# A change to a kernel

A Trainium2 kernel in Tile for eight cores. Each change is traced through the code before it is run; then its result is given, and at the end why.

## The inputs

From the reference program:

~~~python
D_MODEL = 1024
BATCH = 1
SEQ = 1024
DEPTH = 1
CHUNK = 64
QBLOCK = 128
MIX_WIDTH = D_MODEL
DIFF_HEADS = 4
DIFF_DH = 64
DIFF_VD = 2 * DIFF_DH
FOX_HEADS = 8
FOX_DH = 64
ROPE_THETA = 500000.0
ROPE_DIM = DIFF_DH // 4
D_FF = ((8 * D_MODEL // 3 + 255) // 256) * 256
EPS = 1e-5
NEG = -1e30
DIFF_QK_W = DIFF_HEADS * 2 * DIFF_DH
DIFF_V_W = DIFF_HEADS * DIFF_VD
FOX_W = FOX_HEADS * FOX_DH
PROJ_W = 2 * DIFF_QK_W + DIFF_V_W + 3 * FOX_W + FOX_HEADS
SPLITS = (DIFF_QK_W,
          2 * DIFF_QK_W,
          2 * DIFF_QK_W + DIFF_V_W,
          2 * DIFF_QK_W + DIFF_V_W + FOX_W,
          2 * DIFF_QK_W + DIFF_V_W + 2 * FOX_W,
          2 * DIFF_QK_W + DIFF_V_W + 3 * FOX_W)
MIX_WIDTH_2 = D_MODEL
CONV_A_WIDTH = D_MODEL // 4
CONV_A_K = 3
CONV_B_WIDTH = D_MODEL // 4
CONV_B_K = 31
SB_HEAD_DIM = 64
SB_HEADS = (MIX_WIDTH_2 - CONV_A_WIDTH - CONV_B_WIDTH) // SB_HEAD_DIM
SB_WIDTH = SB_HEADS * SB_HEAD_DIM
SB_BLOCK = 128
D_FF_2 = 4 * D_MODEL
def setup_float32(seed=0):
    out = dict(first_inputs(seed))
    for name, value in second_inputs(seed + 1).items():
        if name != "x":
            out[name + "_2"] = value
    return out
def setup_float32(seed=0):
    import zlib
    import numpy as np
    out = dict(_drawn_inputs(seed))
    spreads = {}
    factors = {'lam_q2': 2.773,
     'subln_g': 3.939,
     'norm2_g': 3.525,
     'g_attn_2': 3.025,
     'b_conv_b_2': 22.937,
     'ln_b_g_2': 64.0,
     'ln_b_b_2': 64.0,
     'g_ffn_2': 11.287,
     'g_final_2': 8.032}
    for name, (base, spread) in spreads.items():
        noise = np.random.default_rng([zlib.crc32(name.encode()), seed]).standard_normal(out[name].shape)
        drawn = base * np.exp(spread * noise) if base else spread * noise
        out[name] = __import__('jax').numpy.asarray(drawn.astype(out[name].dtype))
    for name, factor in factors.items():
        out[name] = (out[name] * factor).astype(out[name].dtype)
    return out
def setup_inputs():
    return {k: jnp.asarray(v).astype(jnp.bfloat16) for k, v in setup_float32(0).items()}
~~~

## The kernel

This version passes the check below. Parts that the changes do not touch are left out, as marked.

~~~python
import contextlib
import struct
import ml_dtypes
import numpy as np
import concourse.bass as bass
from concourse import mybir
AX = ("core_a", "core_b", "hbm")
A = mybir.AluOpType
F = mybir.ActivationFunctionType
BF = mybir.dt.bfloat16
F32 = mybir.dt.float32
HF = mybir.dt.float16
GROUPS = [list(range(8))]
NEG = -1e30
WARM0, WARM1, WARM2, WARM3, WARM4, WARM5 = 4, 12, 6, 6, 1, 1
def input_shard_spec():
    return {
        "x": (None, AX, None),
        "w_gate": (None, None, AX),
        "w_up": (None, None, AX),
        "w_down": (None, AX, None),
        "w_ff1_2": (None, None, AX),
        "w_ff2_2": (None, AX, None),
    }
# ... lines 25 to 47 left out
def _const_later():
    s2, s = np.arange(8)[:, None], np.arange(1024)[None, :]
    return np.where(s2 > s // 128, -1.0, 0.0).astype(np.float16)
# ... lines 51 to 67 left out
def kernel(tc, ins, outs):
    with contextlib.ExitStack() as st:
        st.enter_context(tc.manual_schedule())
        _kernel(tc, ins, outs, st)
def _kernel(tc, ins, outs, st):
# ... lines 73 to 84 left out
    def ps(shape=(128, 512), dt=F32):
        return pp.tile(list(shape), dt, name="ps", tag="ps")
    def fill(ap, word):
        return ap.bitcast(F32), struct.unpack("<f", struct.pack("<I", word))[0]
    hT1 = pool.tile([128, 8, 8, 128], HF, name="hT1")
    h2T = pool.tile([128, 2, 8, 8, 64], HF, name="h2T")
    rD = pool.tile([128, 8, 128], HF, name="rD")
    rF = pool.tile([128, 8, 64], HF, name="rF")
    rC = pool.tile([128, 8, 64], HF, name="rC")
    rO = pool.tile([128, 8, 64], HF, name="rO")
    rA = pool.tile([128, 2, 8, 64], F32, name="rA")
    h4T = h2T[:].rearrange("p a r c t -> p a (r c t)").bitcast(BF).rearrange("p a (r c t) -> p a r c t", r=8, c=8)
    x2T = hT1[:].rearrange("p r c t -> p (r c t)").bitcast(BF).rearrange("p (a r c t) -> p a r c t", a=2, r=8, c=8)
    rs = [pool.tile([128, 8, 512], BF, name="rs%d" % h) for h in range(2)]
    xs = s1.tile([128, 1024], BF, name="xs")
    for k, eng in enumerate((nc.sync, nc.scalar)):
        eng.dma_start(out=xs[:, 512 * k : 512 * k + 512], in_=ins["x"][0, :, 512 * k : 512 * k + 512])
    cb = pool.tile([128, 10 * 128 + 96], BF, name="cb")
# ... lines 103 to 109 left out
    eps1 = pool.tile([128, 4], F32, name="eps1")
# ... lines 111 to 114 left out
    warm = pool.tile([128, 1], F32, name="warm")
    nc.scalar.activation(warm[:], e5, F.Sqrt)
    prm = pool.tile([56, 128], BF, name="prm")
    def load_g(k):
        n = ("norm1_g", "norm2_g", "normf_g", "g_attn_2", "g_ffn_2", "g_final_2")[k]
        src = ins[n][:] if len(ins[n].shape) == 1 else ins[n][0]
        nc.sync.dma_start(out=prm[8 * k : 8 * k + 8, :], in_=src.rearrange("(c p) -> c p", p=128))
    rope = s1.tile([128, 2, 2, 512], HF, name="rope")
# ... lines 123 to 128 left out
    wqk = pool.tile([128, 8, 256], BF, name="wqk", tag="wqk")
    wv = pool.tile([128, 8, 193], BF, name="wv", tag="wv")
# ... lines 131 to 142 left out
    )
    def xchg(dst, src, sem, **kw):
        inc = cc.remote_dma_broadcast_einops(dst, src, remote_sem=cc.sems[sem], **kw)
        cc.wait_inc(cc.sems[sem], inc, acquire=[dst])
    QdT = s1.tile([128, 8, 2, 64], HF, name="QdT")
    KdT = s1.tile([128, 8, 2, 64], HF, name="KdT")
    QfT = s1.tile([128, 8, 2, 64], HF, name="QfT")
    KfT = s1.tile([128, 8, 2, 64], HF, name="KfT")
    V = s1.tile([128, 8, 194], HF, name="V")
    wcr = s1.tile([35, 32], BF, name="wcr")
# ... lines 153 to 159 left out
    pre = s1.tile([128, 8], F32, name="pre")
    nc.gpsimd.memset(pre[:, 0:1], 0.0)
    c3 = s1.tile([128, 8, 3], HF, name="c3")
    nc.gpsimd.memset(c3[:, :, 2], 1.0)
    def bc(c, n, k=8):
        return c.unsqueeze(2).to_broadcast([128, k, n])
    def warmup(n):
        if n:
            w = ps()
            for _ in range(n):
                nc.tensor.matmul(w[:], lhsT=ident, rhs=cb[:, 0:512], start=True, stop=True)
    identh = pool.tile([128, 128], HF, name="identh")
    gcol1 = pool.tile([128, 8], F32, name="gcol1")
    g1 = gcol1[:]
    sq0 = s1.tile([128, 1024], BF, name="sq0")
    ss0 = pool.tile([128, 2], F32, name="ss0")
# ... lines 176 to 180 left out
    r0 = pool.tile([128, 1], F32, name="r0")
# ... lines 182 to 185 left out
    hx = s1.tile([128, 1024], HF, name="hx")
# ... lines 187 to 193 left out
    for h in range(2):
        hs = wk.tile([128, 8, 64], HF, name="hs", tag="hs")
# ... lines 196 to 200 left out
    cf = pool.tile([128, 256], F32, name="cf")
    tri, onesf = cf[:, 0:128], cf[:, 128:256]
    rows = s1.tile([1, 128 + 768 + 256 + 8], BF, name="rows")
# ... lines 204 to 213 left out
    brow = pool.tile([1, 32], BF, name="brow")
# ... lines 215 to 219 left out
    xT = pool.tile([128, 8, 128], F32, name="xT", tag="xT")
# ... lines 221 to 225 left out
    def project(h):
# ... lines 227 to 229 left out
        ra = s1.tile([128, 512], HF, name="ra", tag="ra", bufs=2)
        rb = s1.tile([128, 512], HF, name="rb", tag="rb", bufs=2)
# ... lines 232 to 243 left out
    fgc = s1.tile([128, 8], F32, name="fgc")
    def vproj(j, lo, n):
        pv = ps((128, 4, 128))
        for i in range(4):
            for c in range(8):
                nc.tensor.matmul(
                    pv[:, i, 0:n], lhsT=hT1[:, 4 * j + i, c, :], rhs=wv[:, c, lo : lo + n], start=c == 0, stop=c == 7
                )
        r = slice(4 * j, 4 * j + 4)
        nc.vector.tensor_copy(fgc[:, r], pv[:, :, 64])
        nc.scalar.copy(V[:, r, 129:193], pv[:, :, 0:64])
    pvd = [None]
    def vdiff(b):
        if b % 4 == 0:
            pvd[0] = ps((128, 4, 128))
        pv = pvd[0]
        for c in range(8):
            nc.tensor.matmul(
                pv[:, b % 4, :], lhsT=hT1[:, b, c, :], rhs=wv[:, c, 0:128], start=c == 0, stop=c == 7
            )
        if b % 4 == 3:
            nc.scalar.copy(V[:, b - 3 : b + 1, 0:128], pv[:])
    class Att:
        def __init__(self, n, QT, KT, rows, mask, maskt, vlo, vn, osend):
            self.rows, self.mask, self.maskt, self.vlo, self.vn, self.osend = rows, mask, maskt, vlo, vn, osend
            self.Q, self.K = (t[:].rearrange("p r a t -> p (r a t)") for t in (QT, KT))
            self.mx = s1.tile([128, 8, 2], F32, name="mx" + n)
            self.nm = s1.tile([128, 8, 4], BF, name="nm" + n)
            self.PT = [s1.tile([128, 4 * g + 4, 512], HF, name="PT%d%s" % (g, n), tag="PT%d" % g) for g in range(2)]
# ... lines 273 to 285 left out
        def rowmax(self, g):
            r = slice(4 * g, 4 * g + 4)
            nc.vector.tensor_tensor(out=self.nm[:, r, 3], in0=self.mx[:, r, 0], in1=self.mx[:, r, g], op=A.min)
        def maxrow(self, g):
            pm = ps()
            w = self.rows
            for k in range(4):
                nc.tensor.matmul(
                    pm[0:w, k * 128 : k * 128 + 128], lhsT=self.nm[:, 4 * g + k, 4 - w : 4], rhs=ident, start=True, stop=True
                )
            nc.scalar.copy(self.Q[64 : 64 + w, g * 512 : g * 512 + 512], pm[0:w, :])
        def probs(self, g, kts):
            for kt in kts:
                t0, t1 = max(kt * 128, g * 512), g * 512 + 512
                diag = kt >= 4 * g
                p = ps()
                nc.tensor.matmul(
                    p[:, 0 : t1 - t0], lhsT=self.K[:, kt * 128 : kt * 128 + 128], rhs=self.Q[:, t0:t1], start=True, stop=not diag
                )
                if diag:
                    nc.tensor.matmul(p[:, 0:128], lhsT=ident, rhs=self.maskt, start=False, stop=True)
                nc.scalar.activation(self.PT[g][:, kt, t0 - g * 512 : 512], p[:, 0 : t1 - t0], F.Exp)
        def values(self, qt, on_act):
# ... lines 309 to 315 left out
            rd = s1.tile([128, 1], F32, name="rd", tag="rd", bufs=4)
            nc.vector.reciprocal(rd[:], o[:, vn : vn + 1])
            if on_act:
                nc.scalar.activation(self.osend[:, qt, :], o[:, 0:vn], F.Copy, scale=rd[:])
            else:
                nc.vector.tensor_scalar(out=self.osend[:, qt, :], in0=o[:, 0:vn], scalar1=rd[:], scalar2=None, op0=A.mult)
            return rd
    oD = s1.tile([128, 8, 128], HF, name="oD")
    oF = s1.tile([128, 8, 64], HF, name="oF")
# ... lines 325 to 328 left out
    onesr = pool.tile([1, 128], BF, name="onesr")
    nc.gpsimd.memset(onesr[:], 1.0)
    gcol = pool.tile([128, 48], F32, name="gcol")
    g2, gf, ga2, gff, gfin = (gcol[:, 8 * k : 8 * k + 8] for k in range(1, 6))
    gfa = pool.tile([128, 8], F32, name="gfa")
    lams = pool.tile([1, 4], F32, name="lams")
    lamb = pool.tile([128, 2], F32, name="lamb")
    neglam, negbf = lamb[:, 0:1], lamb[:, 1:2]
    project(0)
    lamt = s1.tile([1, 128], F32, name="lamt")
    nc.vector.tensor_copy(lams[:, 3:4], rows[:, 1152:1153])
    nc.vector.tensor_tensor(out=lamt[:], in0=rows[:, 896:1024], in1=rows[:, 1024:1152], op=A.mult)
    nc.vector.tensor_reduce(
        out=lams[:, 0:2], in_=lamt[:].rearrange("o (a b) -> o a b", a=2), op=A.add, axis=mybir.AxisListType.X
    )
    project(1)
# ... lines 345 to 348 left out
    wo = pool.tile([128, 8, 1024], BF, name="wo", tag="wo")
    wg = pool.tile([128, 8, 512], BF, name="wg", tag="wff1")
    wu = pool.tile([128, 8, 352], BF, name="wu")
    wd = pool.tile([128, 3, 1024], BF, name="wd")
# ... lines 353 to 361 left out
    sp = s1.tile([128, 8], F32, name="sp")
# ... lines 363 to 366 left out
    nc.vector.tensor_tensor_scan(
        out=pre[:, 1:8], data0=onesf[:, 0:7], data1=sp[:, 0:7], initial=0.0, op0=A.mult, op1=A.add
    )
    ad.scores(3)
# ... lines 371 to 381 left out
    for g in range(2):
        pk = ps()
        for k in range(4):
            nc.tensor.matmul(pk[0:3, k * 128 : k * 128 + 128], lhsT=c3[:, 4 * g + k, :], rhs=ident, start=True, stop=True)
        nc.scalar.copy(af.K[64:67, g * 512 : g * 512 + 512], pk[0:3, :])
    vdiff(2)
    ad.scores(6)
# ... lines 389 to 391 left out
    nc.vector.tensor_tensor(out=lams[:, 2:3], in0=lams[:, 1:2], in1=lams[:, 0:1], op=A.subtract)
    nc.vector.tensor_scalar(out=lams[:, 2:3], in0=lams[:, 2:3], scalar1=-0.2, scalar2=None, op0=A.add)
    vdiff(3)
    af.scores(0)
# ... lines 396 to 429 left out
    subg = pool.tile([128, 128], F32, name="subg")
# ... lines 431 to 438 left out
    od = pool.tile([128, 4, 128], F32, name="od")
    nc.vector.scalar_tensor_tensor(
        out=od[:], in0=rDv[:, :, 1, :], scalar=neglam, in1=rDv[:, :, 0, :], op0=A.mult, op1=A.add
    )
    sqd = pool.tile([128, 4, 128], F32, name="sqd")
    nc.vector.tensor_tensor(out=sqd[:], in0=od[:], in1=od[:], op=A.mult)
    ssd = pool.tile([128, 4], F32, name="ssd")
    nc.vector.tensor_reduce(out=ssd[:], in_=sqd[:], op=A.add, axis=mybir.AxisListType.X)
    nc.vector.tensor_scalar(out=ssd[:], in0=ssd[:], scalar1=1.0 / 128, scalar2=1e-5, op0=A.mult, op1=A.add)
    nc.gpsimd.tensor_tensor(out=ssd[:], in0=ssd[:], in1=mhalf.to_broadcast([128, 4]), op=A.pow)
    mix = pool.tile([128, 4, 128], HF, name="mix")
# ... lines 450 to 454 left out
    for h in range(4):
        nc.vector.scalar_tensor_tensor(
            out=mix[:, h, :], in0=od[:, h, :], scalar=ssd[:, h : h + 1], in1=subg[:], op0=A.mult, op1=A.mult
        )
    warmup(WARM0 + 2)
    wi2 = ins["w_in_2"][0].rearrange("(c p) n -> p c n", p=128)
    w2b = pool.tile([128, 8, 256], BF, name="w2b", tag="wqk")
    w2qk, w2c = w2b[:, :, 0:128], w2b[:, :, 128:256]
    w2v = pool.tile([128, 8, 193], BF, name="w2v", tag="wv")
# ... lines 464 to 471 left out
    def out_proj(w, first, second, between, after, ptag):
        mT = pool.tile([128, 8, 128], HF, name=ptag, tag=ptag)
        base, b2 = 0, 4
        pos = [[ps((128, 4, 64)) for q in range(2)] for h in range(2)]
        def part(h, b):
            for q in range(2):
                for m in range(4):
                    for k in range(b, b + 4):
                        nc.tensor.matmul(
                            pos[h][q][:, m, :], lhsT=w[:, k, (4 * q + m) * 128 : (4 * q + m) * 128 + 128],
                            rhs=mT[:, k, h * 64 : h * 64 + 64], start=k == base and m == 0, stop=k == b2 + 3 and m == 3,
                        )
                if b == b2:
                    after(h, q, pos[h][q])
        def turn(aps, b):
            pt = ps((128, 4, 128), HF)
            for k, ap in enumerate(aps):
                nc.tensor.transpose(pt[:, k, :], ap, identh)
            nc.vector.tensor_copy(mT[:, b : b + 4], pt[:])
        turn(first, base)
        warmup(2)
        part(0, base)
        if between is None:
            part(1, base)
            turn(second, b2)
        else:
            turn(second, b2)
            between(0)
            part(1, base)
        part(0, b2)
        if between is not None:
            between(1)
        part(1, b2)
    def squares(v, tag="sqh"):
        sq = wk.tile([128, 8, 64], BF, name="sqh", tag=tag)
        nc.scalar.activation(sq[:], v, F.Square)
        return sq
    def colsum(sq, w=None):
        pn = ps()
        for c in range(8):
            nc.tensor.matmul(pn[:, 0:64], lhsT=ones_d if w is None else w[:, c, :], rhs=sq[:, c, :], start=c == 0, stop=c == 7)
        return pn
    def rstd_of(src, eps=None):
        r = wk.tile([128, 64], F32, name="rstd", tag="rstd", bufs=4)
        if eps is None:
            nc.scalar.activation(r[:], src, F.Sqrt)
        else:
            nc.scalar.activation(r[:], src, F.Sqrt, bias=eps)
        nc.vector.reciprocal(r[:], r[:])
        return r
    def scaled(v, g):
        xg = wk.tile([128, 8, 64], F32, name="xg", tag="xg")
        nc.vector.tensor_tensor(out=xg[:], in0=v, in1=bc(g, 64), op=A.mult)
        return xg
    def times(xg, r, dst):
        nc.vector.tensor_tensor(out=dst, in0=xg[:], in1=r[:].unsqueeze(1).to_broadcast([128, 8, 64]), op=A.mult)
    def halves(x):
        return [x[:, :, h * 64 : h * 64 + 64] for h in range(2)]
    x1T = pool.tile([128, 8, 128], F32, name="x1T", tag="x1T")
    part1 = []
    def finish1(h, q, po):
        cr = slice(4 * q, 4 * q + 4)
        xs_, rs_ = x1T[:, cr, h * 64 : h * 64 + 64], xT[:, cr, h * 64 : h * 64 + 64]
        if q == 0:
            part1.append((
                wk.tile([128, 8, 64], BF, name="xb", tag="hs"), wk.tile([128, 8, 64], BF, name="sqh", tag="sqh")
            ))
        xb, sq = part1[h]
        nc.vector.tensor_tensor(out=xb[:, cr], in0=po[:], in1=rs_, op=A.add)
        nc.scalar.activation(sq[:, cr], xb[:, cr], F.Square)
        if h == 0:
            gather_half(xb, 0, q, 4 if q == 0 else 29)
        elif q == 1:
            xchg(rA[:, 0], rstd_of(colsum(part1[0][1])[:, 0:64], e5)[:], 25, repeat="R p f -> S p R f")
            gather_half(xb, 1, None, 5)
        nc.vector.tensor_tensor(out=xs_, in0=po[:], in1=rs_, op=A.add)
    def gather_half(xb, h, q, sem):
        cr = slice(0, 8) if q is None else slice(4 * q, 4 * q + 4)
        xchg(
            h4T[:, h, :, cr, :].rearrange("p r c t -> p r (c t)"), xb[:, cr].rearrange("p c t -> p (c t)"), sem,
            repeat="R p f -> S p R f",
        )
    def rstd1():
        xchg(rA[:, 1], rstd_of(colsum(part1[1][1])[:, 0:64], e5)[:], 26, repeat="R p f -> S p R f")
    bcr = pool.tile([128, 544], F32, name="bcr")
    wcr4 = pool.tile([35, 4, 32], BF, name="wcr4")
    wct = pool.tile([128, 35], F32, name="wct")
    def between1(step):
# ... lines 560 to 567 left out
        nc.tensor.matmul(pb[:], lhsT=onesr[:], rhs=rows[:, 384:896], start=True, stop=True)
        nc.scalar.copy(bcr[:, 0:512], pb[:])
        pb = ps()
        nc.tensor.matmul(pb[:, 0:32], lhsT=onesr[:], rhs=brow[:], start=True, stop=True)
        nc.scalar.copy(bcr[:, 512:544], pb[:, 0:32])
        pw = ps((128, 1024), BF)
        nc.tensor.transpose(pw[:, 0:35], wcr4[:].rearrange("p a b -> p (a b)"), ident[0:35, 0:35])
# ... lines 575 to 582 left out
    s1c.close()
    warmup(3)
    lngb = pool.tile([128, 512], F32, name="lngb")
    gf2 = pool.tile([128, 8], F32, name="gf2")
    gw = pool.tile([128, 8, 128], HF, name="gw")
    wcf = pool.tile([128, 9], F32, name="wcf")
    wB = pool.tile([128, 8, 32], BF, name="wB")
    wA = pool.tile([96, 32], BF, name="wA")
# ... lines 591 to 607 left out
    def pieces(h):
        return ((0, 6), (6, 8)) if h else ((0, 4), (4, 8))
    def down(fp, w, act, ks, h, sem, hooks):
        snd = [
            fp.tile([128, 8, b - a, 64], BF, name="snd%d_%d" % (h, q), tag="snd%d_%d" % (h, q), bufs=1)
            for q, (a, b) in enumerate(pieces(h))
        ]
        pds = {}
        nk = len(ks)
        early = 9 // (nk - 1) + 1
        def part(m, klo, khi):
            if m not in pds:
                pds[m] = ps()
            for k in range(klo, khi):
                kn = ks[k]
                nc.tensor.matmul(
                    pds[m][:], lhsT=w[0:kn, k, m * 128 : m * 128 + 128], rhs=act[0:kn, k, :], start=k == 0, stop=k == nk - 1
                )
        for m in range(early):
            part(m, 0, nk - 1)
        for m in range(8):
            part(m, nk - 1 if m < early else 0, nk)
            q = 0 if m < pieces(h)[0][1] else 1
            a, b = pieces(h)[q]
            dst, src = snd[q][:, :, m - a, :], pds[m][:].rearrange("p (r t) -> p r t", r=8)
            if m % 2 or h:
                nc.scalar.copy(dst, src)
            else:
                nc.vector.tensor_copy(dst, src)
            if m == b - 1:
                xchg(
                    rs[h][:, :, 64 * a : 64 * b], snd[q][:].rearrange("p s m t -> p s (m t)"), sem + q,
                    rearrange="R p S f -> S p R f",
                )
            if m in hooks:
                hooks[m]()
    def reduce_pe(h, resT, dst, then):
        xb = wk.tile([128, 8, 64], BF, name="xb", tag="hs")
        for a, b in pieces(h):
            pr = ps((128, b - a, 64))
            for r in range(8):
                nc.tensor.matmul(pr[:], lhsT=ident, rhs=rs[h][:, r, 64 * a : 64 * b], start=r == 0, stop=r == 7)
            res = resT[:, a:b, h * 64 : h * 64 + 64]
            nc.vector.tensor_tensor(out=xb[:, a:b], in0=pr[:], in1=res, op=A.add)
            then(xb, a, b)
            nc.vector.tensor_tensor(out=dst[:, a:b], in0=pr[:], in1=res, op=A.add)
    class ReduceSteps:
        def __init__(self, h, resT, dst, r2=None, split=512):
            self.h, self.resT, self.dst, self.r2, self.split = h, resT, dst, r2, split
            self.tmp = None
        def steps(self, lo, hi):
            d = self.dst.rearrange("p m t -> p (m t)")
            n = self.split
            for eng, a, b in ((nc.vector, 0, n), (nc.gpsimd, n, 512)):
                if a == b:
                    continue
                for r in range(lo, hi):
                    if r < 7:
                        first = rs[self.h][:, 0, a:b] if r == 0 else d[:, a:b]
                        eng.tensor_tensor(out=d[:, a:b], in0=first, in1=rs[self.h][:, r + 1, a:b], op=A.add)
            if hi == 8:
                if self.r2 is not None:
                    nc.vector.tensor_tensor(
                        out=self.dst, in0=self.dst, in1=self.r2[:].unsqueeze(1).to_broadcast([128, 8, 64]), op=A.mult
                    )
                nc.vector.tensor_tensor(
                    out=self.dst, in0=self.dst, in1=self.resT[:, :, self.h * 64 : self.h * 64 + 64], op=A.add
                )
    x2n = pool.tile([128, 8, 128], F32, name="x2n")
    x2h = [wk.tile([128, 8, 64], F32, name="x2h%d" % h, tag="x2h") for h in range(2)]
    mid = [{}, {}]
    def mid_a(h, xb, a=0, b=8):
        if a == 0:
            mid[h]["sq"] = wk.tile([128, 8, 64], BF, name="sqh", tag="sqh")
        nc.scalar.activation(mid[h]["sq"][:, a:b], xb[:, a:b], F.Square)
        xchg(
            x2T[:, h, :, a:b, :].rearrange("p r c t -> p r (c t)"), xb[:, a:b].rearrange("p c t -> p (c t)"),
            31 if h and b == 8 else 10 + h, repeat="R p f -> S p R f",
        )
    def mid_0():
        xb = wk.tile([128, 8, 64], BF, name="xb", tag="hs")
        nc.vector.tensor_copy(xb[:], x2h[0][:])
        mid_a(0, xb)
    def mid_b(h):
        sq = mid[h]["sq"]
        mid[h]["p1"], mid[h]["p2"] = colsum(sq), colsum(sq, gw)
    def mid_c(h):
        p1, p2 = mid[h]["p1"], mid[h]["p2"]
        u = wk.tile([128, 64], F32, name="u", tag="u")
        nc.vector.tensor_scalar(out=u[:], in0=p1[:, 0:64], scalar1=1e-6, scalar2=1e-11, op0=A.mult, op1=A.add)
        nc.vector.tensor_tensor(out=u[:], in0=u[:], in1=p2[:, 0:64], op=A.add)
        xchg(rA[:, h], rstd_of(u[:])[:], 27 + h, repeat="R p f -> S p R f")
        r1 = wk.tile([128, 64], F32, name="rstd", tag="rstd", bufs=4)
        nc.scalar.activation(r1[:], p1[:, 0:64], F.Sqrt, bias=e5)
        nc.vector.reciprocal(r1[:], r1[:])
        mid[h]["r1"] = r1
    def mid_d(h):
        r1 = mid[h]["r1"]
        xg = wk.tile([128, 8, 64], F32, name="xg", tag="xg")
        nc.gpsimd.tensor_tensor(out=xg[:], in0=x2h[h][:], in1=bc(gf, 64), op=A.mult)
        nc.gpsimd.tensor_tensor(
            out=x2n[:, :, h * 64 : h * 64 + 64], in0=xg[:], in1=r1[:].unsqueeze(1).to_broadcast([128, 8, 64]), op=A.mult
        )
    gfa8 = pool.tile([128, 8], F32, name="gfa8")
    def scale_w2():
        for c in range(8):
            nc.gpsimd.tensor_scalar(
                out=w2qk[:, c, 0:64], in0=w2qk[:, c, 0:64], scalar1=gfa8[:, c : c + 1], scalar2=None, op0=A.mult
            )
            nc.gpsimd.tensor_scalar(
                out=w2b[:, c, 64:256], in0=w2b[:, c, 64:256], scalar1=gfa[:, c : c + 1], scalar2=None, op0=A.mult
            )
            nc.gpsimd.tensor_scalar(
                out=w2v[:, c, 0:96], in0=w2v[:, c, 0:96], scalar1=gfa[:, c : c + 1], scalar2=None, op0=A.mult
            )
    def scale_wf1():
        for c in range(8):
            nc.vector.tensor_scalar(
                out=wf1[:, c, :], in0=wf1[:, c, :], scalar1=gff[:, c : c + 1], scalar2=None, op0=A.mult
            )
    fpc = contextlib.ExitStack()
    fp = fpc.enter_context(tc.sbuf_pool(name="fp", bufs=2, reuse_waits="tile"))
    red0 = ReduceSteps(0, x1T, x2h[0][:], None, 320)
    for h in range(2):
        act = fp.tile([128, 4, 512], BF, name="act", tag="act")
        for m, mm in enumerate((128, 128, 96)):
            pg, pu = ps(), ps()
            halved = h == 0 and m == 0
            for lo, hi in ((0, 4), (4, 8)) if halved else ((0, 8),):
                for po, w in ((pg, wg), (pu, wu)):
                    for c in range(lo, hi):
                        nc.tensor.matmul(
                            po[0:mm], lhsT=w[:, c, m * 128 : m * 128 + mm], rhs=h4T[:, h, :, c, :], start=c == 0, stop=c == 7
                        )
            if halved:
                rstd1()
            sg = fp.tile([128, 512], F32, name="sg", tag="sg")
            um = fp.tile([128, 512], F32, name="um", tag="um", bufs=1)
            rr = rA[0:mm, h].rearrange("p r t -> p (r t)")
            nc.vector.tensor_tensor(out=sg[0:mm], in0=pg[0:mm], in1=rr, op=A.mult)
            nc.scalar.activation(sg[0:mm], sg[0:mm], F.Silu)
            nc.vector.tensor_tensor(out=um[0:mm], in0=pu[0:mm], in1=rr, op=A.mult)
            nc.vector.tensor_tensor(out=act[0:mm, m, :], in0=sg[0:mm], in1=um[0:mm], op=A.mult)
            if h == 0 and m == 0:
                later_parameters()
                nc.vector.tensor_scalar(out=gfa8[:], in0=gfa[:], scalar1=0.125, scalar2=None, op0=A.mult)
                scale_w2()
            if h == 0 and m == 1:
                wo2 = pool.tile([128, 8, 1024], BF, name="wo2", tag="wo")
                wf2 = pool.tile([128, 4, 1024], BF, name="wf2")
                for t in (wo2, wf2):
                    nc.vector.memset(t[0:1, 0, 0:1], 0.0)
                nc.sync.dma_start(out=wo2[:], in_=ins["w_out_2"][0].rearrange("(c p) n -> p c n", p=128))
                nc.sync.dma_start(out=wf2[:], in_=ins["w_ff2_2"][0].rearrange("(c p) n -> p c n", p=128))
            if h == 1 and m:
                red0.steps(4 * m - 4, 4 * m)
            if h == 1 and m == 2:
                wf1 = pool.tile([128, 8, 512], BF, name="wf1", tag="wff1")
                nc.sync.dma_start(out=wf1[:], in_=ins["w_ff1_2"][0].rearrange("(c p) n -> p c n", p=128))
        if h == 0:
            down(fp, wd, act, (128, 128, 96), h, 6, {})
        else:
            down(
                fp, wd, act, (128, 128, 96), h, 8,
                {1: mid_0, 3: scale_wf1, 5: lambda: mid_b(0), 7: lambda: mid_c(0)},
            )
# ... lines 774 to 776 left out
    Q2T = s3.tile([128, 8, 2, 64], HF, name="Q2T")
    K2T = s3.tile([128, 8, 2, 64], HF, name="K2T")
    us = s3.tile([96, 1026], HF, name="us")
    bs = s3.tile([128, 1056], HF, name="bs")
    u0 = s3.tile([32, 8, 2, 64], HF, name="u0")
    ga0 = s3.tile([32, 8, 2, 64], HF, name="ga0")
    th = s3.tile([32, 8, 2, 64], F32, name="th")
    r2A = s3.tile([32, 8, 64], F32, name="r2A")
    vT = s3.tile([96, 8, 2, 64], HF, name="vT")
# ... lines 786 to 788 left out
    def rows2(ap):
        return ap.rearrange("p (r t) -> p r t", r=8)
    def proj_qk(h):
        pq = ps()
        for c in range(8):
            nc.tensor.matmul(pq[:], lhsT=w2qk[:, c, :], rhs=x2T[:, h, :, c, :], start=c == 0, stop=c == 7)
        for t, b0 in ((Q2T, 0), (K2T, 64)):
            nc.vector.tensor_tensor(out=t[0:64, :, h, :], in0=rows2(pq[b0 : b0 + 64]), in1=rA[b0 : b0 + 64, h], op=A.mult)
    def proj(ref, w, n, h, lo, hi):
        if lo == 0:
            ref[h] = ps()
        for c in range(lo, hi):
            nc.tensor.matmul(
                ref[h][0:n], lhsT=w[:, c, 0:n], rhs=x2T[:, h, :, c, :], start=c == 0, stop=c == 7
            )
    def proj_c(h, lo, hi):
        proj(pcs, w2c, 128, h, lo, hi)
    def proj_v(h, lo, hi):
        proj(pvs, w2v, 96, h, lo, hi)
        if hi == 8:
            nc.vector.tensor_tensor(out=vT[:, :, h, :], in0=rows2(pvs[h][0:96]), in1=rA[0:96, h], op=A.mult)
    def gate(h):
        nc.vector.tensor_tensor(out=th[:, :, h, :], in0=rows2(pcs[h][96:128]), in1=rA[96:128, h], op=A.mult)
        nc.scalar.activation(th[:, :, h, :], th[:, :, h, :], F.Tanh, scale=0.5)
    def gated(h):
        g = ga0[:, :, h, :]
        nc.vector.tensor_tensor(out=g, in0=rows2(pcs[h][64:96]), in1=rA[64:96, h], op=A.mult)
        nc.vector.scalar_tensor_tensor(out=g, in0=th[:, :, h, :], scalar=1.0, in1=g, op0=A.add, op1=A.mult)
    def square_r(h):
        nc.gpsimd.tensor_tensor(out=r2A[:], in0=rA[0:32, h], in1=rA[0:32, h], op=A.mult)
    def evac_c(h):
        pcx = pcs[h]
        ac = s3.tile([32, 512], F32, name="ac", tag="ac")
        nc.vector.tensor_tensor(out=rows2(ac[:]), in0=rows2(pcx[0:32]), in1=r2A[:], op=A.mult)
        nc.vector.tensor_tensor(out=u0[:, :, h, :], in0=rows2(pcx[32:64]), in1=rows2(ac[:]), op=A.mult)
    proj_c(0, 0, 4)
    reduce_pe(1, x1T, x2h[1][:], lambda xb, a, b: mid_a(1, xb, a, b))
    for t in (Q2T, K2T):
        nc.gpsimd.memset(*fill(t[64:128].rearrange("p r a t -> p (r a t)"), 0))
# ... lines 828 to 845 left out
    V2 = s3.tile([128, 8, 96], HF, name="V2")
    def turn_v():
        pv = ps((128, 8, 128), HF)
        vf = vT[:].rearrange("p r a t -> p (r a t)")
        for r in range(8):
            nc.tensor.transpose(pv[:, r, 0:96], vf[:, r * 128 : r * 128 + 128], identh[0:96, 0:96])
        nc.vector.tensor_copy(V2[:], pv[:, :, 0:96])
    Q2f = Q2T[:].rearrange("p r a t -> p (r a t)")
    K2f = K2T[:].rearrange("p r a t -> p (r a t)")
    Lt = [s3.tile([128, 4 * g + 4, 512], HF, name="Lt%d" % g) for g in range(2)]
    aT = [s3.tile([128, 4 * g + 4, 512], HF, name="aT%d" % g) for g in range(2)]
    def zmat(p, g, sb, stop):
        t0, t1 = max(sb * 128, g * 512), g * 512 + 512
        diag = sb >= 4 * g
        nc.tensor.matmul(
            p[:, 0 : t1 - t0], lhsT=K2f[:, sb * 128 : sb * 128 + 128], rhs=Q2f[:, t0:t1], start=True, stop=stop and not diag
        )
        if diag:
            nc.tensor.matmul(p[:, 0:128], lhsT=ident, rhs=mask_s, start=False, stop=stop)
        return t0, t1
    def softplus(g, sbs):
        for sb in sbs:
            p = ps()
            t0, t1 = zmat(p, g, sb, True)
            nc.scalar.activation(Lt[g][:, sb, t0 - g * 512 : 512], p[:, 0 : t1 - t0], F.Softplus)
    def suffixes(g):
        pz = ps()
        for sb in range(4 * g + 4):
            t0 = max(sb * 128, g * 512) - g * 512
            nc.tensor.matmul(
                pz[0:8, t0:512], lhsT=hot[:, sb, :], rhs=Lt[g][:, sb, t0:512], start=sb == 0, stop=sb == 4 * g + 3
            )
        hi, lo = (Q2f[b0 : b0 + 8, g * 512 : g * 512 + 512] for b0 in (64, 96))
        nc.vector.tensor_scalar(out=hi, in0=pz[0:8, :], scalar1=60000.0, scalar2=None, op0=A.min)
        nc.vector.scalar_tensor_tensor(out=lo, in0=pz[0:8, :], scalar=60000.0, in1=hi, op0=A.min, op1=A.subtract)
    def weights(g, sbs):
        for sb in sbs:
            p = ps()
            t0, t1 = zmat(p, g, sb, False)
            nc.tensor.matmul(p[:, 0 : t1 - t0], lhsT=neg_u, rhs=Lt[g][:, sb, t0 - g * 512 : 512], start=False, stop=True)
            nc.scalar.activation(aT[g][:, sb, t0 - g * 512 : 512], p[:, 0 : t1 - t0], F.Exp)
    cs = s3.tile([128, 8, 64], HF, name="cs")
    def conv_b(j):
        for i in range(4):
            t0 = (4 * j + i) * 128
            for k in range(8):
                nc.tensor.matmul(
                    pcvs[j][:, i, 32:64], lhsT=bs[:, t0 + 4 * k : t0 + 4 * k + 128], rhs=wB[:, k, :],
                    start=k == 0, stop=k == 7,
                )
    oS = s3.tile([128, 8, 64], HF, name="oS")
    def values2(j):
        po = ps((128, 2, 256))
        for i in range(2):
            tb = 2 * j + i
            for sb in range(tb + 1):
                nc.tensor.matmul(
                    po[:, i, 0:64], lhsT=aT[tb // 4][:, sb, (tb % 4) * 128 : (tb % 4) * 128 + 128], rhs=V2[:, sb, 0:64],
                    start=sb == 0, stop=sb == tb,
                )
        (nc.scalar.copy if j > 1 else nc.vector.tensor_copy)(oS[:, 2 * j : 2 * j + 2, :], po[:, :, 0:64])
    u0f = u0[:].rearrange("p r a t -> p (r a t)")
    ga0f = ga0[:].rearrange("p r a t -> p (r a t)")
# ... lines 909 to 918 left out
    for i in range(4):
        (nc.gpsimd if i % 2 else nc.vector).tensor_copy(bs[32 * i : 32 * i + 32, 30 - i : 1054 - i], ga0f)
    evac_c(1)
    suffixes(0)
    softplus(1, range(4, 8))
    for k in range(3):
        (nc.vector if k == 2 else nc.gpsimd).tensor_copy(us[32 * k : 32 * k + 32, 2 - k : 1026 - k], u0f)
    turn_v()
    pcvs = [ps((128, 4, 128)) for j in range(2)]
# ... lines 928 to 930 left out
    for j in range(2):
# ... lines 932 to 934 left out
        nc.vector.tensor_tensor(
            out=cs[:, 4 * j : 4 * j + 4, 32:64], in0=pcvs[j][:, :, 32:64],
            in1=bcr[:, 512:544].unsqueeze(1).to_broadcast([128, 4, 32]), op=A.add,
        )
        nc.vector.tensor_tensor(
# ... lines 940 to 945 left out
    gb = pool.tile([128, 256], F32, name="gb")
    gbv = gb[:].rearrange("p (r c) -> p r c", r=8)
    bst = pool.tile([128, 6], F32, name="bst")
    nc.vector.bn_stats(out=bst[:], in_=rC[:, :, 32:64])
    mv = pool.tile([128, 2], F32, name="mv")
    nc.vector.bn_aggr(out=mv[:], in_=bst[:])
    rl = pool.tile([128, 1], F32, name="rl")
    nc.vector.tensor_scalar(out=rl[:], in0=mv[:, 1:2], scalar1=1e-5, scalar2=None, op0=A.add)
    nc.gpsimd.tensor_tensor(out=rl[:], in0=rl[:], in1=mhalf, op=A.pow)
    nc.vector.tensor_scalar(
        out=gbv, in0=rC[:, :, 32:64], scalar1=mv[:, 0:1], scalar2=rl[:], op0=A.subtract, op1=A.mult
    )
    nc.vector.tensor_tensor(out=gb[:], in0=gb[:], in1=lngb[:, 0:256], op=A.mult)
    nc.vector.tensor_tensor(out=gb[:], in0=gb[:], in1=lngb[:, 256:512], op=A.add)
    tb_ = pool.tile([128, 256], F32, name="tb_")
    mix2 = pool.tile([128, 512], HF, name="mix2")
    nc.gpsimd.tensor_copy(mix2[:, 0:256].rearrange("p (r c) -> p r c", r=8), rC[:, :, 0:32])
    nc.scalar.activation(tb_[:], gb[:], F.Tanh)
    for j in range(4):
        values2(j)
    nc.vector.scalar_tensor_tensor(out=mix2[:, 256:512], in0=tb_[:], scalar=1.0, in1=gb[:], op0=A.add, op1=A.mult)
    xchg(rO[:], oS[:], 13, rearrange="R p S f -> S p R f")
    s3c.close()
    late = st.enter_context(tc.sbuf_pool(name="late", bufs=1, reuse_waits="tile"))
    warmup(WARM5)
    x3p = late.tile([128, 2, 8, 64], F32, name="x3p")
    part3, sq3 = [], []
    ms2 = late.tile([128, 2, 64], F32, name="ms2")
    dg = late.tile([128, 8, 128], BF, name="dg")
    x3T = pool.tile([128, 8, 128], F32, name="x3T", tag="xT")
    def finish2(h, q, po):
        cr = slice(4 * q, 4 * q + 4)
        xs_, rs_ = x3T[:, cr, h * 64 : h * 64 + 64], x2n[:, cr, h * 64 : h * 64 + 64]
        if q == 0:
            part3.append(wk.tile([128, 8, 64], BF, name="xb", tag="hs"))
            sq3.append(wk.tile([128, 8, 64], BF, name="sqh", tag="sqh"))
        xb = part3[h]
        nc.vector.tensor_tensor(out=xb[:, cr], in0=po[:], in1=rs_, op=A.add)
        if h == 0:
            gather_half(xb, 0, q, 14 if q == 0 else 30)
        elif q == 1:
            gather_half(xb, 1, None, 15)
        nc.vector.tensor_tensor(out=xs_, in0=po[:], in1=rs_, op=A.add)
        nc.scalar.activation(sq3[h][:, cr], xs_, F.Square)
        if h and q:
            nc.scalar.activation(warm[:], e5, F.Sqrt)
    def means2():
        xs_ = halves(x3T)
        sums = [colsum(sq) for sq in sq3]
        for h in range(2):
            ms = late.tile([128, 64], F32, name="ms_%d" % h)
            nc.vector.tensor_scalar(out=ms[:], in0=sums[h][:, 0:64], scalar1=1e-6, scalar2=None, op0=A.add)
            nc.vector.scalar_tensor_tensor(out=ms2[:, h, :], in0=ms[:], scalar=1e-6, in1=ms[:], op0=A.mult, op1=A.mult)
            nc.gpsimd.tensor_tensor(
                out=x3p[:, h], in0=xs_[h], in1=ms[:].unsqueeze(1).to_broadcast([128, 8, 64]), op=A.mult
            )
        for c in range(8):
            nc.vector.tensor_scalar(out=dg[:, c, :], in0=ident, scalar1=gfin[:, c : c + 1], scalar2=None, op0=A.mult)
# ... lines 1004 to 1007 left out
    )
    warmup(WARM2)
    outv = out[0].rearrange("(r t) d -> t r d", t=128)
    class Unit:
        def __init__(self, h, t0, n, y_all, sem, parts):
            self.h, self.t0, self.n, self.y_all, self.sem, self.parts = h, t0, n, y_all, sem, parts
            self.w = late.tile([128, 8, n], BF, name="w%d" % sem)
            self.sq = late.tile([128, 8, n], BF, name="sq%d" % sem)
            self.py = None
        def x3(self, a, b):
            return x3p[:, self.h, a:b, self.t0 : self.t0 + self.n]
        def squares(self, a, b):
            nc.scalar.activation(self.sq[:, a:b], self.w[:, a:b], F.Square)
        def reduce(self, a, b, base):
            self.pr = ps((128, b - a, self.n))
            for r in range(8):
                nc.tensor.matmul(
                    self.pr[:], lhsT=ident, rhs=rs[1][:, r, base + a * self.n : base + b * self.n], start=r == 0, stop=r == 7
                )
            nc.vector.tensor_tensor(out=self.w[:, a:b], in0=self.pr[:], in1=self.x3(a, b), op=A.add)
            self.squares(a, b)
        def transpose(self, a, b):
            if a == 0:
                self.py = [ps() for k in range(2)]
            for c in range(a, b):
                nc.tensor.matmul(
                    self.py[c // 4][0 : self.n, (c % 4) * 128 : (c % 4) * 128 + 128], lhsT=self.w[:, c, :], rhs=dg[:, c, :],
                    start=True, stop=True,
                )
        def norm(self):
            n = self.n
            pn = ps()
            nc.tensor.matmul(
                pn[0:n, 0:1], lhsT=ms2[0:1, self.h, self.t0 : self.t0 + n], rhs=onesf[0:1, 0:1], start=True, stop=False
            )
            for c in range(8):
                nc.tensor.matmul(pn[0:n, 0:1], lhsT=self.sq[:, c, :], rhs=ones_d[:, 0:1], start=False, stop=c == 7)
            self.r = late.tile([n, 1], F32, name="r%d" % self.sem)
            nc.scalar.activation(self.r[:], pn[0:n, 0:1], F.Sqrt)
            nc.vector.reciprocal(self.r[:], self.r[:])
        def gather(self):
            n = self.n
            y = late.tile([n, 1024], BF, name="y%d" % self.sem)
            nc.vector.tensor_scalar(out=y[:, 0:512], in0=self.py[0][0:n, :], scalar1=self.r[:], scalar2=None, op0=A.mult)
            nc.scalar.activation(y[:, 512:1024], self.py[1][0:n, :], F.Copy, scale=self.r[:])
            for q in range(self.parts):
                c = slice(q * 1024 // self.parts, (q + 1) * 1024 // self.parts)
                xchg(self.y_all[:, :, c], y[:, c], self.sem + q, repeat="R p f -> S p R f")
        def store(self):
            t = self.t0 + 64 * self.h
            for q in range(self.parts):
                c = slice(q * 1024 // self.parts, (q + 1) * 1024 // self.parts)
                nc.sync.dma_start(out=outv[t : t + self.n, :, c], in_=self.y_all[:, :, c])
    units = [
        Unit(0, 0, 64, hT1[0:64].rearrange("p a b c -> p (a b c)").bitcast(BF).rearrange("p (r d) -> p r d", r=8), 18, 1),
        Unit(1, 0, 32, h2T[0:32].rearrange("p a b c d -> p (a b c d)").bitcast(BF).rearrange("p (r d) -> p r d", r=8), 19, 1),
        Unit(1, 32, 32, h2T[32:64].rearrange("p a b c d -> p (a b c d)").bitcast(BF).rearrange("p (r d) -> p r d", r=8), 20, 2),
    ]
    fpc = contextlib.ExitStack()
    fp = fpc.enter_context(tc.sbuf_pool(name="fp2", bufs=2, reuse_waits="tile"))
    acc0 = x1T[:].rearrange("p c t -> p (c t)")[:, 0:512]
    def reduce0(eng, a, b):
        w0, x0 = (v.rearrange("p m t -> p (m t)") for v in (units[0].w[:], x3p[:, 0]))
        for r in range(8):
            first = x0[:, a:b] if r == 0 else acc0[:, a:b]
            dst = w0 if r == 7 else acc0
            eng.tensor_tensor(out=dst[:, a:b], in0=first, in1=rs[0][:, r, a:b], op=A.add)
    for h in range(2):
        act = fp.tile([128, 4, 512], BF, name="act", tag="act")
        pgs = {}
        def gate2(m, lo, hi):
            if lo == 0:
                pgs[m] = ps()
            for c in range(lo, hi):
                nc.tensor.matmul(
                    pgs[m][:], lhsT=wf1[:, c, m * 128 : m * 128 + 128], rhs=h4T[:, h, :, c, :], start=c == 0, stop=c == 7
                )
        if h == 0:
            for lo, hi in ((0, 4), (4, 8)):
                for m in range(2):
                    gate2(m, lo, hi)
        for m in range(4):
            if m not in pgs:
                gate2(m, 0, 8)
            pg = pgs[m]
            if h == 0 and m == 0:
                means2()
            rl_ = fp.tile([128, 512], F32, name="rl_", tag="sg")
            nc.scalar.activation(rl_[:], pg[:], F.Relu)
            if h == 1 and m < 3:
                nc.scalar.activation(act[:, m, :], rl_[:], F.Square)
            else:
                nc.vector.tensor_tensor(out=act[:, m, :], in0=rl_[:], in1=rl_[:], op=A.mult)
            if h == 1 and m == 0:
                reduce0(nc.vector, 0, 256)
                reduce0(nc.gpsimd, 384, 512)
                reduce0(nc.vector, 256, 384)
        if h == 0:
            down(fp, wf2, act, (128,) * 4, h, 16, {})
    units[0].squares(0, 8)
    def down_quarter(u, spans, sem, hooks):
        av = act[:].rearrange("p k (r a t) -> p k a r t", r=8, a=2)
        base = 256 * u
        pds = {}
        def part(m, klo, khi):
            if m not in pds:
                pds[m] = ps((128, 1 if m >= 6 else 2, 8, 32))
            for i in range(pds[m].shape[1]):
                for k in range(klo, khi):
                    nc.tensor.matmul(
                        pds[m][:, i], lhsT=wf2[:, k, (m + i) * 128 : (m + i) * 128 + 128], rhs=av[:, k, u],
                        start=k == 0 and i == 0, stop=k == 3 and i == pds[m].shape[1] - 1,
                    )
        early = 3 if u == 0 else 0
        if early:
            part(0, 0, early)
            part(2, 0, early)
        for q, (lo, hi) in enumerate(spans):
            snd = fp.tile([128, 8, hi - lo, 32], BF, name="sq%d_%d" % (u, q), tag="sq%d_%d" % (u, q), bufs=1)
            for m in [m for m in (0, 2, 4, 6, 7) if lo <= m < hi]:
                part(m, early if m < 4 else 0, 4)
                n = pds[m].shape[1]
                dst, srcp = snd[:, :, m - lo : m - lo + n, :], pds[m][:].rearrange("p i r t -> p r i t")
                (nc.vector.tensor_copy if m in (2, 6) else nc.scalar.copy)(dst, srcp)
                if m in hooks:
                    hooks[m]()
            xchg(
                rs[1][:, :, base + 32 * lo : base + 32 * hi], snd[:].rearrange("p s m t -> p s (m t)"), sem + q,
                rearrange="R p S f -> S p R f",
            )
    def close0():
        units[0].transpose(0, 8)
        units[0].norm()
        units[0].gather()
    down_quarter(0, ((0, 8),), 22, {0: close0})
    down_quarter(1, ((0, 6), (6, 8)), 23, {})
    nc.gpsimd.tensor_copy(units[0].y_all[0:1, 0, 0:1], units[0].y_all[0:1, 0, 0:1])
    units[0].store()
    fpc.close()
    warmup(WARM4)
    a, b = units[1:]
    a.reduce(0, 8, 0)
    b.reduce(0, 6, 256)
    a.transpose(0, 8)
    a.norm()
    b.reduce(6, 8, 256)
    a.gather()
    b.transpose(0, 8)
    b.norm()
    b.gather()
    a.store()
    b.store()
~~~

## The check

Each version is built for the chip and then run in the instruction-level simulator with its race detector on. The run must end, and the outputs must be finite and agree with the reference within bounds. A version can fail by a data race, a semaphore race, a deadlock, NaN or inf, wrong values, a read of memory that it has not written, or a refusal by the build. The simulator fills memory that was never written with NaN and refuses most reads of bytes that still belong to an earlier tile. Tile gives a tile its slot at its first write; tiles of one tag take their slots in the order in which the code first writes them, while other ready work may be reordered; a deadlock over slots is found when the kernel is built.

## Change 1, to the kernel above

~~~diff
--- before.py
+++ after.py
@@ -1060,11 +1060,15 @@
                 nc.sync.dma_start(out=outv[t : t + self.n, :, c], in_=self.y_all[:, :, c])
     units = [
         Unit(0, 0, 64, hT1[0:64].rearrange("p a b c -> p (a b c)").bitcast(BF).rearrange("p (r d) -> p r d", r=8), 18, 1),
-        Unit(1, 0, 32, h2T[0:32].rearrange("p a b c d -> p (a b c d)").bitcast(BF).rearrange("p (r d) -> p r d", r=8), 19, 1),
+        Unit(1, 0, 32, hT1[64:96].rearrange("p a b c -> p (a b c)").bitcast(BF).rearrange("p (r d) -> p r d", r=8), 19, 1),
         Unit(1, 32, 32, h2T[32:64].rearrange("p a b c d -> p (a b c d)").bitcast(BF).rearrange("p (r d) -> p r d", r=8), 20, 2),
     ]
     fpc = contextlib.ExitStack()
     fp = fpc.enter_context(tc.sbuf_pool(name="fp2", bufs=2, reuse_waits="tile"))
+    def close0():
+        units[0].transpose(0, 8)
+        units[0].norm()
+        units[0].gather()
     acc0 = x1T[:].rearrange("p c t -> p (c t)")[:, 0:512]
     def reduce0(eng, a, b):
         w0, x0 = (v.rearrange("p m t -> p (m t)") for v in (units[0].w[:], x3p[:, 0]))
@@ -1072,41 +1076,57 @@
             first = x0[:, a:b] if r == 0 else acc0[:, a:b]
             dst = w0 if r == 7 else acc0
             eng.tensor_tensor(out=dst[:, a:b], in0=first, in1=rs[0][:, r, a:b], op=A.add)
-    for h in range(2):
-        act = fp.tile([128, 4, 512], BF, name="act", tag="act")
-        pgs = {}
-        def gate2(m, lo, hi):
-            if lo == 0:
-                pgs[m] = ps()
-            for c in range(lo, hi):
-                nc.tensor.matmul(
-                    pgs[m][:], lhsT=wf1[:, c, m * 128 : m * 128 + 128], rhs=h4T[:, h, :, c, :], start=c == 0, stop=c == 7
-                )
-        if h == 0:
-            for lo, hi in ((0, 4), (4, 8)):
-                for m in range(2):
-                    gate2(m, lo, hi)
-        for m in range(4):
-            if m not in pgs:
-                gate2(m, 0, 8)
-            pg = pgs[m]
-            if h == 0 and m == 0:
-                means2()
-            rl_ = fp.tile([128, 512], F32, name="rl_", tag="sg")
-            nc.scalar.activation(rl_[:], pg[:], F.Relu)
-            if h == 1 and m < 3:
-                nc.scalar.activation(act[:, m, :], rl_[:], F.Square)
-            else:
-                nc.vector.tensor_tensor(out=act[:, m, :], in0=rl_[:], in1=rl_[:], op=A.mult)
-            if h == 1 and m == 0:
-                reduce0(nc.vector, 0, 256)
-                reduce0(nc.gpsimd, 384, 512)
-                reduce0(nc.vector, 256, 384)
-        if h == 0:
-            down(fp, wf2, act, (128,) * 4, h, 16, {})
-    units[0].squares(0, 8)
+    def squares_dve(u):
+        nc.vector.tensor_tensor(out=u.sq[:], in0=u.w[:], in1=u.w[:], op=A.mult)
+    act = fp.tile([128, 4, 512], BF, name="act", tag="act")
+    pgs = {}
+    def gate2(m, lo, hi):
+        if lo == 0:
+            pgs[m] = ps()
+        for c in range(lo, hi):
+            nc.tensor.matmul(
+                pgs[m][:], lhsT=wf1[:, c, m * 128 : m * 128 + 128], rhs=h4T[:, 0, :, c, :], start=c == 0, stop=c == 7
+            )
+    for lo, hi in ((0, 4), (4, 8)):
+        for m in range(2):
+            gate2(m, lo, hi)
+    for m in range(4):
+        if m not in pgs:
+            gate2(m, 0, 8)
+        if m == 0:
+            means2()
+        rl_ = fp.tile([128, 512], F32, name="rl_", tag="sg")
+        nc.scalar.activation(rl_[:], pgs[m][:], F.Relu)
+        nc.vector.tensor_tensor(out=act[:, m, :], in0=rl_[:], in1=rl_[:], op=A.mult)
+    down(fp, wf2, act, (128,) * 4, 0, 16, {})
+    act = fp.tile([128, 4, 512], BF, name="act", tag="act")
+    def gate_unit(u, m):
+        pg = ps((128, 8, 32))
+        for c in range(8):
+            nc.tensor.matmul(
+                pg[:], lhsT=wf1[:, c, m * 128 : m * 128 + 128], rhs=h4T[:, 1, :, c, 32 * u : 32 * u + 32],
+                start=c == 0, stop=c == 7,
+            )
+        rl_ = fp.tile([128, 512], F32, name="rl_", tag="sg")
+        rv, av = rl_[:, 0:256], act[:, m, 256 * u : 256 * u + 256]
+        nc.scalar.activation(rv, pg[:].rearrange("p r t -> p (r t)"), F.Relu)
+        if u == 1 and m == 3:
+            nc.vector.tensor_tensor(out=av, in0=rv, in1=rv, op=A.mult)
+        else:
+            nc.scalar.activation(av, rv, F.Square)
+    def store0():
+        nc.sync.dma_start(out=outv[0:64, :, :], in_=units[0].y_all[:, :, :])
+    acc1 = x1T[:].rearrange("p c t -> p (c t)")[:, 512:768].rearrange("p (m t) -> p m t", t=32)
+    def reduce1(eng, a, b):
+        u = units[1]
+        for r in range(8):
+            first = u.x3(a, b) if r == 0 else acc1[:, a:b]
+            dst = u.w[:, a:b] if r == 7 else acc1[:, a:b]
+            eng.tensor_tensor(
+                out=dst, in0=first, in1=rs[1][:, r, 32 * a : 32 * b].rearrange("p (m t) -> p m t", t=32), op=A.add
+            )
     def down_quarter(u, spans, sem, hooks):
-        av = act[:].rearrange("p k (r a t) -> p k a r t", r=8, a=2)
+        av = act[:].rearrange("p k (a r t) -> p k a r t", r=8, a=2)
         base = 256 * u
         pds = {}
         def part(m, klo, khi):
@@ -1118,42 +1138,50 @@
                         pds[m][:, i], lhsT=wf2[:, k, (m + i) * 128 : (m + i) * 128 + 128], rhs=av[:, k, u],
                         start=k == 0 and i == 0, stop=k == 3 and i == pds[m].shape[1] - 1,
                     )
-        early = 3 if u == 0 else 0
-        if early:
-            part(0, 0, early)
-            part(2, 0, early)
+        early = 3
+        part(0, 0, early)
+        part(2, 0, early)
         for q, (lo, hi) in enumerate(spans):
             snd = fp.tile([128, 8, hi - lo, 32], BF, name="sq%d_%d" % (u, q), tag="sq%d_%d" % (u, q), bufs=1)
             for m in [m for m in (0, 2, 4, 6, 7) if lo <= m < hi]:
                 part(m, early if m < 4 else 0, 4)
                 n = pds[m].shape[1]
                 dst, srcp = snd[:, :, m - lo : m - lo + n, :], pds[m][:].rearrange("p i r t -> p r i t")
-                (nc.vector.tensor_copy if m in (2, 6) else nc.scalar.copy)(dst, srcp)
+                (nc.vector.tensor_copy if u == 0 and m in (2, 6) else nc.scalar.copy)(dst, srcp)
                 if m in hooks:
                     hooks[m]()
             xchg(
                 rs[1][:, :, base + 32 * lo : base + 32 * hi], snd[:].rearrange("p s m t -> p s (m t)"), sem + q,
                 rearrange="R p S f -> S p R f",
             )
-    def close0():
-        units[0].transpose(0, 8)
-        units[0].norm()
-        units[0].gather()
-    down_quarter(0, ((0, 8),), 22, {0: close0})
+    gate_unit(0, 0)
+    reduce0(nc.vector, 0, 256)
+    reduce0(nc.gpsimd, 384, 512)
+    reduce0(nc.vector, 256, 384)
+    squares_dve(units[0])
+    for m in range(1, 4):
+        gate_unit(0, m)
+    gate_unit(1, 0)
+    down_quarter(0, ((0, 8),), 22, {2: close0})
+    store0()
+    for m in range(1, 4):
+        gate_unit(1, m)
+    a, b = units[1:]
+    reduce1(nc.gpsimd, 6, 8)
+    reduce1(nc.vector, 0, 6)
+    squares_dve(a)
     down_quarter(1, ((0, 6), (6, 8)), 23, {})
-    nc.gpsimd.tensor_copy(units[0].y_all[0:1, 0, 0:1], units[0].y_all[0:1, 0, 0:1])
-    units[0].store()
     fpc.close()
-    warmup(WARM4)
-    a, b = units[1:]
-    a.reduce(0, 8, 0)
-    b.reduce(0, 6, 256)
     a.transpose(0, 8)
     a.norm()
+    a.gather()
+    warmup(WARM4)
+    b.reduce(0, 6, 256)
+    b.transpose(0, 6)
     b.reduce(6, 8, 256)
-    a.gather()
-    b.transpose(0, 8)
+    b.transpose(6, 8)
     b.norm()
     b.gather()
+    nc.gpsimd.tensor_copy(a.y_all[0:1, 0, 0:1], a.y_all[0:1, 0, 0:1])
     a.store()
     b.store()
~~~

### Trace

1. Diff, in order.
 - Unit 1's `y_all` moves from `h2T[0:32]` to `hT1[64:96]`, with semaphore 19 unchanged.
 - `close0` moves up with the same body.
 - The h loop is unrolled: h=0 keeps `gate2`, and h=1 becomes `gate_unit(u, m)` on 256-column halves of `act`.
 - Unit 0's squares move from ScalarE to VectorE.
 - `store0` replaces `units[0].store()`, and the GpSimd touch before it is gone.
 - `acc1`/`reduce1` sum unit 1 on VectorE and GpSimd instead of PE, in `x1T` columns 512:768.
 - `av` is regrouped as `(a r t)`; `early` is 3 for both u; the hook moves from 0 to 2; u=1 copies are all ScalarE.
 - The tail is reordered, unit b transposes in two parts, and a GpSimd touch of `a.y_all` is added.

2. Size of the new view. `hT1` holds 8·8·128 = 8192 two-byte elements per partition, which is `r=8` by `d=1024` in BF. Partitions 64:96 are 32 rows, matching n=32. They are disjoint from unit 0's 0:64. The source `y` stays a 32-row tile.

3. Can a remote write to `hT1[64:96]` hit a core still reading `x2T`, which aliases those bytes? `a.gather()` follows `a.norm()`, which needs `squares_dve(a)`, hence `reduce1`, which reads `rs[1][:, r, 0:256]` for r 0..7. Those rows come from all eight cores under semaphore 22. A core sends 22 only after its `down_quarter(0)` matmuls and copies, behind all its `x2T` projections in PE order. The Trainium skill (TensorE) states that matmuls complete in program order. So all readers are finished before any core writes.

4. Unit 2 still uses `h2T[32:64]`, the memory of `h4T`, and 22 now leaves before `gate_unit(1,1..3)` has read `h4T`. Is unit b late enough? `b.gather()` needs `b.reduce(0,6)` and `b.reduce(6,8)`, thus 23 and 24 from every core. Each sends them after `part(m, 3, 4)` read `act[:,3]` of u=1, itself after `gate_unit(1,3)`. That covers every `h4T` read. Leaving unit 1 at `h2T[0:32]` would have been exposed by the early 22; the move takes it away.

5. Layout of `act`. `gate_unit` takes `h4T[:, 1, :, c, 32u:32u+32]`, shape [128,8,32], into `pg` of the same shape (1 KiB). It writes r-major into `act[:, m, 256u:256u+256]`. The regrouped `av` gives a=2, r=8, t=32; `av[:, k, u]` starts at 256u with element 32r+t. u=0, r=0, t=0 is column 0; u=1, r=3, t=5 is 256+101; u=1, r=7, t=31 is 511. Writer and reader agree, and a still selects tokens 32a..32a+31. The upper half of `rl_` is neither written nor read.

6. Accumulation in `part` with `early=3`. For u=1, m=0 the first call runs i=0, k=0,1,2 and then i=1, k=0,1,2; only i=0, k=0 has start. The tile is 2·8·32·4 = 2048 bytes, one bank. Start clears the whole bank's bits, i=1 then overwrites and accumulates, and the later k=3 calls add. Stop falls on i=1, k=3. m=4, 6, 7 run k 0..3 whole. Sound, since no second start lands in that bank.

7. `reduce1` by hand. GpSimd a=6, b=8: r=0 is x3(6,8) + rs columns 192:256 into `acc1[:,6:8]`; r=3 adds to acc1; r=7 writes `u.w[:,6:8]`. VectorE covers 0:6, columns 0:192. Sender column 32m+t from `p s m t` matches. Every `acc1` element is written at r=0 before its read. `x1T` has 1024 fp32 columns, so 512:768 is free of `acc0`; `x1T` was last read by `reduce_pe(1, x1T, ...)`. All operands are SBUF, so GpSimd can access them. `w` is rounded to BF only at the end, as in `reduce0`. `x3p[:,1]` is written by `means2()`, called at m=0.

8. Does unit 0 still have its producers before `close0`? Three `reduce0` calls cover 0:256, 384:512 and 256:384; `squares_dve(units[0])` follows, then `close0` at m=2. `dg` and `ms2` come from `means2`. Both inputs of the square are the same tile, so start quadrants match.

9. Cross-core or in-queue cycles? Unit 0 needs 16/17, sent by every core before any `gate_unit`. Inside `down_quarter(0)`, the m=0 and m=2 copies come first, then `close0` sends 18, then 22 leaves. `reduce1` waits for 22 with `gate_unit(1,3)`'s VectorE multiply already ahead of it. `down_quarter(1)` evacuates only on ScalarE, so the wait on VectorE cannot block 23/24. If remote DMAs issue from GpSimd, its wait for 22 sits behind this core's own 18 and 22. `store0` waits for 18, likewise already sent. Every wait refers to an earlier send on each core.

10. PSUM tag order. The pool's count is in left-out lines, but eight banks bound it. In `down_quarter(0)` pds0 and pds2 are evacuated before `close0` takes py, py, pn; pds4 follows after unit 0's readers are queued. In the tail the order is a.py×2, a.pn, warmup, b.pr, b.py×2, b.pr, b.pn. `a.gather` is queued before warmup, so its py readers do not depend on later tiles. At most two py plus a pr or pn stay open, below the four-plus concurrent tiles that `down` already opens with `early = 9 // 3 + 1 = 4`.

11. Split transpose. `b.transpose(0,6)` allocates py because a==0; `(6,8)` writes `py[1]` columns 256:512. Each starts and stops alone; a start clears bits, not data, so columns 0:256 survive. `b.w[:,6:8]` is written by `b.reduce(6,8)` just before, and `b.sq` is complete before `b.norm()`.

12. The removed GpSimd touch: did it carry the wait for unit 0? `xchg` calls `cc.wait_inc(..., acquire=[dst])` on the `y_all` view, and `store0` reads exactly that view on sync, so it has its own acquire. `out` rows 0:64 equal t = 0+64·0. The new touch of `a.y_all` reads row 0 of partition 64 after acquire 19, copies it onto itself, and precedes `a.store()`; it follows `b.gather`, so it delays no send.

13. Pools. `act`, `sg` and `sq{u}_{q}` keep tags and sizes; `y` and `r` tiles are the same late tiles. No growth. `a, b = units[1:]` shadows nothing used by the helpers, whose a and b are parameters.

14. Weighing: no fault is met in the printed lines. The riskiest new access is the remote write of unit 1 into `hT1[64:96]`, closed by `reduce1` reading `rs[1][:, r, ...]` from all eight cores first; the early-sent 22 against `h4T` is closed by the relocation. What remains is the exchange helper's treatment of the dropped touch. The forecast is a pass.

Verdict before the run: it passes the check (chance of passing: 86 in 100).

### Result

The version passed the check.

## Why change 1 passed

A near version failed with a data race:

~~~text
concourse.bass_interp.WorkerRaceCondition: Worker process crashed during simulation: 1 (exit code 1), 2 (exit code 1), 3 (exit code 1), 4 (exit code 1), 5 (exit code 1), 6 (exit code 1), 7 (exit code 1)
Worker 1 raised bass_rust.RaceCondition: Multi-core race on h2T_109: prior op issued by core 0, current op issued by core 7 (detected on core 0)
WRITE(h2T_109) without proper synchronization with prior op READ(h2T_109) which is core 0 PE instruction #2579, but this WRITE is only synchronized with core 0 PE instructions through #2545.
[cut]
~~~

From that version to this one:

~~~diff
--- before.py
+++ after.py
@@ -1061,5 +1061,5 @@
     units = [
         Unit(0, 0, 64, hT1[0:64].rearrange("p a b c -> p (a b c)").bitcast(BF).rearrange("p (r d) -> p r d", r=8), 18, 1),
-        Unit(1, 0, 32, h2T[0:32].rearrange("p a b c d -> p (a b c d)").bitcast(BF).rearrange("p (r d) -> p r d", r=8), 19, 1),
+        Unit(1, 0, 32, hT1[64:96].rearrange("p a b c -> p (a b c)").bitcast(BF).rearrange("p (r d) -> p r d", r=8), 19, 1),
         Unit(1, 32, 32, h2T[32:64].rearrange("p a b c d -> p (a b c d)").bitcast(BF).rearrange("p (r d) -> p r d", r=8), 20, 2),
     ]
~~~

The easiest place to break is the memory that `a.gather()` fills on other cores. The rule comes from the message: a remote write must be ordered after every receiver's earlier reads of the bytes that it overwrites.

`a.gather()` waits, through `reduce1` and `squares_dve(a)`, for semaphore 22 from all eight cores. Each core sends 22 at the end of `down_quarter(0, ((0, 8),), 22, {2: close0})`, before its own `gate_unit(1, 1)` to `gate_unit(1, 3)` have read `h4T[:, 1, :, c, 32 * u : 32 * u + 32]`. `h4T` is `h2T` recast, and those matmuls read all 128 partitions. A 22 from every core therefore does not show that its `h4T` reads are over.

With `h2T[0:32]` as unit 1's `y_all`, core 7's write met core 0's PE instruction #2579, while it was ordered only through #2545. The message names only the tensor, the cores, the engine and the ids. The write is `a.gather()`, since the one line that differs changes only its destination; the read is a matmul of `gate_unit(1, 1)` to `gate_unit(1, 3)`, since no other reads of `h2T` on PE come after the matmuls that 22 covers. `hT1[64:96]` removes the overlap: its `x2T` readers precede each core's 22. Unit 2 may keep `h2T[32:64]`, because `b.norm()` needs 23 and 24 from every core, sent after `part(m, 3, 4)` used the u=1 `act[:, 3]`.

The trace in hindsight. The forecast was right. Step 4 decided it: "Leaving unit 1 at `h2T[0:32]` would have been exposed by the early 22" is what the near run reported, and step 3 gives the order that makes `hT1[64:96]` safe. Step 10 is false at "At most two py plus a pr or pn stay open": at `b.reduce(6, 8, 256)` the ScalarE read of unit a's `py[1]` in `a.gather()` is queued earlier but not necessarily finished, so three py plus one can be live. Unit a's `py[0]` is done by then, since its VectorE read comes before the write of `b.w[:, 0:6]` that `b.transpose(0, 6)` needs. No cycle follows, since the read of `py[1]` waits on nothing later. Step 10 also rested on a pool size in left-out lines. The pass settles its slot doubt and step 12's dropped touch, for the checker; the chip is not run.

To carry over. When a change sends a signal earlier or splits the work behind it, list every read on the receiving cores that the signal used to follow, and check that memory reused as a remote destination, aliases included, has no reader left after it, unless the remote write also waits for a later signal that follows that reader.
